# A change to a kernel

A Trainium2 kernel in raw Bass. Each change is traced through the code before it is run; then its result is given, and at the end why.

## The inputs

From the reference program:

~~~python
D_MODEL = 1024
BATCH = 1
SEQ = 256
DEPTH = 2
CTX_LEN = 256
GRID_W = 64
EPS = 1e-6
A_HEADS = 4
A_QK = 128
A_V = 256
A_WIDTH = A_HEADS * A_V
A_CHUNK = 64
F_BIAS_LO = 3.0
F_BIAS_HI = 6.0
B_HEADS = 8
B_QK = 64
B_V = 128
B_WIDTH = B_HEADS * B_V
B_QBLOCK = 128
ROPE_AXIS_DIM = B_QK // 2
ROPE_THETA = 10000.0
C_GROUPS = 4
C_GROUP_DIM = 256
C_WIDTH = C_GROUPS * C_GROUP_DIM
N_BRANCH = 3
COL_SIZES = (
    A_HEADS * A_QK, A_HEADS * A_QK, A_WIDTH, 4 * A_HEADS, A_WIDTH, A_WIDTH,
    B_HEADS * 2 * B_QK, B_HEADS * 2 * B_QK, B_WIDTH, B_WIDTH,
    C_WIDTH, C_WIDTH,
    N_BRANCH * D_MODEL,
)
D_IN = 2 * A_HEADS * A_QK + 3 * A_WIDTH + 4 * A_HEADS + 4 * B_HEADS * B_QK + 2 * B_WIDTH + 2 * C_WIDTH + N_BRANCH * D_MODEL
HEAD_DIM = 64
MEM_LEN = 256
Q_BLOCK = 128
NEG = -1e30
A_HEADS_2 = 8
A_KV_HEADS = 2
B_KV_HEADS = 2
B_WINDOW = 128
C_HEADS = 8
C_Q_RANK = 256
C_KV_RANK = 128
C_NOPE = 64
C_ROPE = 32
C_V = 64
D_HEADS = 8
D_WIN_R = 8
D_WIN_C = 16
X_HEADS = 4
def setup_inputs(seed=0):
    out = dict(first_inputs(seed))
    for name, value in second_inputs(seed + 1).items():
        if name != "x":
            out[name + "_2"] = value
    return out
def setup_inputs(seed=0):
    import zlib
    import numpy as np
    out = dict(_drawn_inputs(seed))
    spreads = {}
    factors = {'norm_w': 7.103,
     'a_norm_w': 8.0,
     'q_norm_w': 8.0,
     'k_norm_w': 8.0,
     'lambda_q1': 6.69,
     'lambda_k1': 5.162,
     'lambda_q2': 5.05,
     'lambda_k2': 6.487,
     'subln_w': 8.0,
     'g_mix_2': 3.146,
     'g_qa_2': 8.0,
     'g_ka_2': 8.0,
     'sink_b_2': 64.0,
     'g_cq_2': 8.0,
     'g_ckv_2': 8.0,
     'rpb_d_2': 4.803,
     'g_xq_2': 7.324,
     'g_mem_2': 4.435,
     'g_ffn_2': 3.16}
    for name, (base, spread) in spreads.items():
        noise = np.random.default_rng([zlib.crc32(name.encode()), seed]).standard_normal(out[name].shape)
        drawn = base * np.exp(spread * noise) if base else spread * noise
        out[name] = jnp.asarray(drawn.astype(out[name].dtype))
    for name, factor in factors.items():
        out[name] = (out[name] * factor).astype(out[name].dtype)
    return out
~~~

## The kernel

This version passes the check below. Parts that the changes do not touch are left out, as marked.

~~~python
import math
from contextlib import ExitStack
import numpy as np
import concourse.bass as bass
from concourse import mybir
F32 = mybir.dt.float32
F32R = mybir.dt.float32r
I32 = mybir.dt.int32
ALU = mybir.AluOpType
ACT = mybir.ActivationFunctionType
AX = mybir.AxisListType.X
EPS = 1e-6
# ... lines 13 to 24 left out
    def add(tag, parts, k0=0, kn=8, kind="conv"):
# ... lines 26 to 158 left out
    def wait_ge(self, signal, *events):
        if not self.real:
            return
        v = max(signal.at[event] for event in events)
        if self.seen.get(signal.name, 0) < v:
            self.seen[signal.name] = v
            self.x.wait_ge(signal.sem, v)
    def wait_own(self, signal):
        if self.real and signal.n and self.seen.get(signal.name, 0) < signal.n:
            self.seen[signal.name] = signal.n
            self.x.wait_ge(signal.sem, signal.n)
def program(nc, wpk, xin, memt, vec, tabs, tabs2, rpb, out):
# ... lines 171 to 182 left out
    with ctx:
# ... lines 184 to 187 left out
        PS = ctx.enter_context(nc.psum_tensor("PS", [128, 8, 512], F32))
# ... lines 189 to 211 left out
        pe_step = signal("pe_step")
        hi_split = signal("hi_split")
        hi_pool = signal("hi_pool")
        act_step = signal("act_step")
        lo_split = signal("lo_split")
        dve_step = signal("dve_step")
        pool_step = signal("pool_step")
# ... lines 219 to 234 left out
        rope2d, rope1d, ropec, winm = (tab(512).rearrange("p (t c) -> p t c", t=2) for _ in range(4))
        perm2, permc = tab(128), tab(128)
        assert at[0] == 140 + NT2
        def tm(off, shape):
            n = int(np.prod(shape))
            v = TM[:, off:off + n]
            if len(shape) == 2:
                v = v.rearrange("p (a b) -> p a b", a=shape[0])
            elif len(shape) == 3:
                v = v.rearrange("p (a b c) -> p a b c", a=shape[0], b=shape[1])
            return v
# ... lines 246 to 411 left out
        xk, xv, Q, K = tm(5120, [4, 256]), tm(6144, [2, 512]), tm(7168, [4, 256]), tm(8192, [2, 256])
        VV, QB, tB = tm(8704, [2, 256]), tm(9216, [4, 256]), tm(1024, [2, 256])
        kraw, sqk = tm(4608, [2, 256]), tm(1536, [256])
# ... lines 415 to 468 left out
        def tensor_program(P):
# ... lines 470 to 518 left out
            def spread(b, y, n, g, at_, *events):
                m = 128 // g
                for i in range(n // 128):
                    c = y[:, at_ + g * i:at_ + g * i + g]
                    if g == 1:
                        t = turned(bank(b)[:, 128 * i:128 * i + 128], c.to_broadcast([128, 128]))
                        continue
                    for q in range(g):
                        t = mm(bank(b)[m * q:m * q + m, 128 * i:128 * i + 128], c[:, q:q + 1].to_broadcast([128, m]), ident)
# ... lines 528 to 557 left out
            def lam(l):
# ... lines 559 to 561 left out
                mm(bank(6)[:, 0:2], one[0:64, 0:1].to_broadcast([64, 128]), small[0:64, 0:2]).then_inc(*pe_step.mark(("lam", l)))
# ... lines 563 to 599 left out
            def branch_a(l):
# ... lines 601 to 652 left out
                def columns():
                    P.wait_ge(dve_step, ("a_rc", l))
                    for d in range(2):
                        for j in range(4):
                            for q, src in enumerate((a_r[d], a_m[d])):
                                t = P.x.transpose(bank(7 - d)[:, 16 * q + 4 * j:16 * q + 4 * j + 4], src[:, 128 * j:128 * j + 128],
# ... lines 659 to 727 left out
            def merge(l, br, last):
# ... lines 729 to 737 left out
                def value(u, c, j, *events):
# ... lines 739 to 745 left out
                    proj_t(bank(2 + j % 2)[:, 0:N], u, c, 128, YB, lambda k: ((dve_step if br == "a" else pool_step), ("YB", l, br, k)), 0, 8, t0, N,
# ... lines 747 to 868 left out
            def branch_b(l):
# ... lines 870 to 882 left out
                for c in range(2):
                    t = mm(bank(6)[:, 256 + 64 * c:320 + 64 * c], vcol(("qnw", "knw")[c] + str(l))[0:64].to_broadcast([64, 128]),
# ... lines 885 to 887 left out
                for n in range(B_BASE[l]):
# ... lines 889 to 891 left out
                    if (a := B_QK[l].get(n % B_PER[l])) is not None:
                        for c, x in enumerate("qk"):
                            P.wait_ge(pool_step, ("b_ready", l, p, x, 1))
# ... lines 895 to 921 left out
            def branch_c(l):
# ... lines 923 to 925 left out
                P.wait_ge(pool_step, "half")
# ... lines 927 to 1088 left out
            def heads(stage, n_heads, qf, kf, vf, ofun, first_s, first_t, ofree, need, between=None):
                def scores(s):
                    if stage[0] == "ab" and s == 4:
                        P.wait_ge(act_step, "window")
                    for h in (2 * s, 2 * s + 1):
                        need(h)
                        P.wait_ge(*freed(stage, h - 4)) if s >= 2 else first_s(h)
                    banded = stage[0] == "ab" and s >= 4
                    for qt in range(2):
                        for h in (2 * s, 2 * s + 1):
                            t = mm(v2(s_bank(stage, h))[:, qt], qf(h, qt), kf(h), qt == 0 or not banded, not banded)
# ... lines 1100 to 1107 left out
                def denominators(p):
                    for h in (2 * p, 2 * p + 1):
                        if stage[0] == "x":
                            P.wait_ge(dve_step, (stage, "rc", h))
                        ofree(h)
                    if stage[0] == "x":
                        for h in (2 * p, 2 * p + 1):
                            for qt in range(2):
                                t = turned(y_bank(stage, h)[:, 256 + 128 * qt:384 + 128 * qt], head_rc(h, qt).to_broadcast([128, 128]))
                            t.then_inc(*pe_step.mark((stage, "den", h)))
                        return
                    P.wait_ge(pool_step, (stage, "rc_wide", p))
# ... lines 1120 to 1122 left out
                def values(p):
                    for h in (2 * p, 2 * p + 1):
                        P.wait_ge(act_step, (stage, "wt", h))
                    for kb in range(2):
                        for h in (2 * p, 2 * p + 1):
                            t = mm(ofun(h), vf(h, kb), SMT[:, h % 2, kb], kb == 0, kb == 1)
# ... lines 1129 to 1152 left out
                for s in range(n_heads // 2 + 2):
                    if between:
                        between(s)
                    if s == 1:
                        keep({"ab": 0, "cd": 3, "x": 7}[stage[0]], 0 if stage[0] == "ab" else 4)
# ... lines 1158 to 1174 left out
            def rope(key, src, n, perm, m, b, after):
                P.wait_ge(*after)
                for i in range(n):
                    t = mm(bank(b)[0:m, 256 * i:256 * i + 256], perm[0:m, 0:m], src[0:m, i])
                t.then_inc(*pe_step.mark((key, "rot")))
            def self_attention():
                hm = normed("gmix0")
                P.wait_ge(consts_in, "second")
                u = place["ab_k", 0]
                P.wait_ge(act_step, ("x_k", 0, 0))
                two(u, 0, GA, hm, "ab_k")
# ... lines 1186 to 1192 left out
                for i in range(4):
                    kind, j = divmod(i, 2)
                    u = place["ab_q", i]
                    if i >= 2:
                        P.wait_ge(dve_step, ("ab_q", i - 2))
                    elif i == 0:
                        P.wait_ge(dve_step, "ab_k")
                    else:
                        P.wait_ge(act_step, "ab_v")
                    for c in range(2):
                        proj_t(bank(j)[:, 256 * c:256 * c + 256], u, 128 * c, 128, GA, hm, 0, 8, 0, 256, ("ab_q", i),
                               *([("unit", u)] if c else []))
                        if c == 0 and i == 0:
# ... lines 1206 to 1213 stand in the diff
                        if c == 0 and i == 3:
                            P.wait_ge(act_step, ("ab_qsq", 1))
                            P.wait_ge(dve_step, ("ab_q_norm", 0))
                            sums(6, [tm(512, [512])], 512, b_ocol, 2, 0, ("ab_q_sums", 1))
# ... lines 1218 to 1236 stand in the diff
                    p, o = h % 8, 64 * (h % 2)
                    return (Q, QB)[h // 8][o:o + 64, p // 2, 128 * qt:128 * qt + 128]
                def kf(h):
                    return K[64 * (h % 2):64 * (h % 2) + 64, h // 8]
                def vf(h, kb):
                    o = 128 * (h // 8) + 64 * (h % 2)
                    return VV[:, kb, o:o + 64]
                def ofun(h):
                    return y_bank(("ab", 0), h)[64 * (h % 2):64 * (h % 2) + 64, 0:256]
                def ofree(h):
                    P.wait_ge(*((dve_step, (("ab", 0), "o", h // 2 - 2)) if h >= 4 else (act_step, ("x_v", 0, h // 2))))
                def need(h):
                    P.wait_ge(dve_step, "ab_q1_rope" if h < 8 else "ab_q3_rope")
                    P.wait_ge(act_step, "ab_v")
# ... lines 1251 to 1258 stand in the diff
                u = place["cq", 0]
                P.wait_ge(dve_step, ("dn", 0, 6))
                by_steps(0, u, 0, GB, hm, 8, "cq", ("unit", u))
                norm_sums("gmix1")
                u = place["ckv", 0]
                P.wait_ge(dve_step, ("dn", 0, 7))
                proj_t(bank(1)[:, 0:256], u, 0, 128, GB, hm, 0, 8, 0, 256, "ckv")
                norm_spread("gmix1")
                P.wait_ge(dve_step, "cq_raw")
                w, v = weights(u)
                for k in range(8):
                    for n_, (a_, b_) in enumerate(((w, GB[0]), (w, GB[1]), (v, GB[0]))):
# ... lines 1271 to 1301 left out
                for h in range(8):
# ... lines 1303 to 1306 left out
                    if h in (3, 5, 7):
# ... lines 1308 to 1310 left out
                        rope(f"qc{i}", QC[:, 2 * i:2 * i + 2], 2, permc, 96, 6 + (i + 0) % 2, (act_step, ("qc", i)))
                u = place["ukv", 0]
                P.wait_ge(dve_step, "ckv")
                for h in range(8):
                    if h == 2:
                        P.wait_ge(dve_step, "qc1_rope")
                        rope("qc3", QC[:, 6:8], 2, permc, 96, 7, (act_step, ("qc", 3)))
# ... lines 1318 to 1327 left out
                def qf(h, qt):
                    o = 64 * (h % 2)
                    return QC[0:96, h, 128 * qt:128 * qt + 128] if h < 8 else QD[o:o + 64, h % 8 // 2, 128 * qt:128 * qt + 128]
                def kf(h):
                    o = 64 * (h % 2)
                    return KC[0:96, h] if h < 8 else KD[o:o + 64, h % 8 // 2]
                def vf(h, kb):
                    return VC_[:, kb, h] if h < 8 else VD[:, kb, 64 * (h % 8):64 * (h % 8) + 64]
                def ofun(h):
                    return y_bank(("cd", 0), h)[64 * (h % 2):64 * (h % 2) + 64, 0:256]
                def ofree(h):
                    P.wait_ge(dve_step, (("cd", 0), "o", h // 2 - 2)) if h >= 4 else P.wait_ge(act_step, ("vc", 1))
                def need(h):
# ... lines 1341 to 1344 left out
                heads(("cd", 0), 16, qf, kf, vf, ofun, lambda h: None, lambda h: None, ofree, need)
# ... lines 1346 to 1349 left out
            def second_block(l):
# ... lines 1351 to 1370 left out
                def need(h):
# ... lines 1372 to 1376 left out
                def ofree(h):
                    if h >= 2:
                        P.wait_ge(act_step, (("x", l), "exp", h - 2))
                heads(("x", l), 4, lambda h, qt: Q[:, h, 128 * qt:128 * qt + 128], lambda h: x_keys(l, h),
                      lambda h, kb: x_values(l, h, kb), lambda h: bank(h)[:, 0:256],
                      lambda h: None, lambda h: None, ofree, need, last_queries)
# ... lines 1383 to 1409 left out
                for j in range(8):
                    for i in range(2):
# ... lines 1412 to 1414 left out
                        proj_halves(bank(dn_bank(j)), u, 0, MID, lambda k: (pool_step, ("mid", l, k)), 11 * i, 11,
                                    ("dn", l, j, i), ("unit", u), start=i == 0, stop=i == 1)
            P.wait_ge(consts_in, "first")
            P.wait_ge(pool_step, "constants")
# ... lines 1419 to 1462 left out
        def scalar_program(A):
# ... lines 1464 to 1510 left out
            def branch_a(l):
# ... lines 1512 to 1517 left out
                def factors_spread(h):
# ... lines 1519 to 1526 left out
                    for d in range(2):
                        A.x.dma_start(a_factor(d, h), factors_d[d, h:h + 1].to_broadcast([128, 512])).then_inc(*factors_in[h % 2].mark((l, h), by=16))
# ... lines 1529 to 1542 left out
                if l:
                    A.wait_ge(pool_step, ("m_sum", l - 1, "c", 7))
# ... lines 1545 to 1662 left out
            def merge(l, br, last):
                t0, N = lay(l)
                def gate(j):
                    A.wait_ge(projected, ("m_gate", l, br, j))
                    if j >= 3:
                        if br == "a":
                            A.wait_ge(dve_step, ("m_value", l, br, j - 3))
                        else:
                            A.wait_ge(pool_step, ("m_sum", l, br, j - 3))
# ... lines 1672 to 1675 left out
                def merged(ks):
                    for k in ks:
                        A.wait_ge(projected, ("m_gate", l, br, 7))
                        A.wait_ge(pool_step, ("m_sum", l, br, k))
# ... lines 1680 to 1752 left out
            def chunk_b(l, n):
                p, kind, t_ = b_chunk(l, n)
                i = t_ // 2
                if t_ % 2:
                    A.wait_ge(projected, ("b_" + kind, l, p, t_))
                    src = bank(b_bank(l, kind, i))
                    if kind in "qk":
# ... lines 1760 to 1765 left out
                        act(b_qn[c][:, 2 * i:2 * i + 2].rearrange("p t d -> p (t d)"), src, ACT.Square, ("b_sq", l, p, kind, i), scale=0.125)
                    elif kind == "v":
                        if p >= 2:
                            A.wait_ge(pe_step, ("b_pv", l, p - 2, 2 * B_NT[l] - 1))
                        act(b_v[p % 2][:, 2 * i:2 * i + 2].rearrange("p t a d -> p (t a d)"), src, ACT.Copy, ("b_v", l, p, i))
                    else:
                        if p >= 2:
                            A.wait_ge(dve_step, ("b_yo", l, p - 2, 1 - l))
                        act(b_z[p % 2][:, 2 * i:2 * i + 2].rearrange("p t a d -> p (t a d)"), src, ACT.Tanh, ("b_zt", l, p, i), scale=0.5)
# ... lines 1775 to 1790 left out
            def branch_c(l):
# ... lines 1792 to 1800 left out
                def gated(g):
                    A.wait_ge(pool_step, ("c_y", l, g, 1))
# ... lines 1803 to 1808 left out
                for g in range(4):
                    if g % 2 == 0:
# ... lines 1811 to 1813 left out
                        else:
                            A.wait_ge(pool_step, ("m_sum", l, "b", 7))
# ... lines 1816 to 1821 left out
                    for c in range(2):
                        A.wait_ge(projected, ("c_z", l, g, c))
                        if g > l:
                            A.wait_ge(pool_step, ("c_y", l, g - 1 - l, 1))
# ... lines 1826 to 1901 left out
            def heads(stage, n_heads, masked, scale, sink, between):
# ... lines 1903 to 1969 left out
            def self_attention():
                A.wait_ge(projected, "ab_k")
                act(sqk, bank(0)[:, 0:256], ACT.Square, "ab_ksq")
                used("ab_k", 0)
# ... lines 1974 to 1979 left out
                for i in range(4):
                    kind, j = divmod(i, 2)
                    A.wait_ge(projected, ("ab_q", i))
                    if kind == 0:
                        act(tm(512 * j, [512]), bank(j), ACT.Square, ("ab_qsq", j))
                    used("ab_q", i)
# ... lines 1986 to 1994 left out
                heads(("ab", 0), 16, lambda h: False, lambda h, qt: 0.125,
# ... lines 1996 to 2043 left out
            def second_block(l):
# ... lines 2045 to 2050 left out
                def queries(j):
                    A.wait_ge(projected, ("xq", l, j))
                    act(Q[:, 2 * j:2 * j + 2], v2(j), ACT.Copy, ("xq", l, j))
# ... lines 2054 to 2060 left out
                heads(("x", l), 4, lambda h: False, lambda h, qt: invq[:, qt:qt + 1], lambda h: None, between)
# ... lines 2062 to 2103 left out
            A.wait_ge(pool_step, "sc_zero")
# ... lines 2105 to 2151 left out
        def vector_program(D):
            def tt(o, a, b, op, *events):
                return D.x.tensor_tensor(o, a, b, op).then_inc(*dve_step.mark(*events))
# ... lines 2155 to 2158 left out
            def stt(o, a, s, b, op0, op1, *events):
                return D.x.scalar_tensor_tensor(out=o, in0=a, scalar=s, in1=b, op0=op0, op1=op1).then_inc(*dve_step.mark(*events))
# ... lines 2161 to 2183 left out
            def root(y, t, ss, *events, more=None, eps=0.0):
# ... lines 2185 to 2197 left out
                stt(t, t, -0.5 * 0.375, v, ALU.mult, ALU.mult)
                D.wait_own(dve_step)
                stt(y, t, 1.5 * 0.375, y, ALU.add, ALU.mult)
# ... lines 2201 to 2203 left out
                stt(t, t, 64 / 9, v, ALU.mult, ALU.mult)
                D.wait_own(dve_step)
                stt(t, t, -10 / 3, t, ALU.add, ALU.mult)
                D.wait_own(dve_step)
                stt(y, t, 5.0, y, ALU.add, ALU.mult, *events)
            def accumulated(total, square, first, *events):
                if first:
                    stt(total, total, EPS * 1024 / 128, square, ALU.add, ALU.add, *events)
# ... lines 2212 to 2236 left out
            def ada_turn(q):
# ... lines 2238 to 2242 left out
                tt(ada[:, l, 2 * j:2 * j + 2, :], group_sums, vcol(f"bada{l}", 2 * j, 2).unsqueeze(2).to_broadcast([128, 2, 2]), ALU.add, ("ada", q))
# ... lines 2244 to 2248 left out
            def scales(l):
                D.wait_own(dve_step)
                for c in range(2):
                    stt(s1[:, :, c], ada[:, l, 8:16, c], 1.0, vcol(f"norm{l}", 0, 8), ALU.add, ALU.mult, ("s1", l))
            def modulated1():
                D.wait_ge(pe_step, ("rstd", 1))
                for k in range(9):
# ... lines 2256 to 2260 left out
                    if k:
                        D.wait_ge(act_step, ("H", 1, k - 1))
                        for c, tg in GROUPS:
                            stt(H[1][:, k - 1, tg:tg + 256], xs[:, k - 1, tg:tg + 256], ada[:, 1, k - 1, c:c + 1],
                                H[0][:, k - 1, tg:tg + 256], ALU.add, ALU.subtract, ("H", 1, k - 1))
            def head_scales(i):
                D.wait_own(dve_step)
                stt(s1[:, 2 * i:2 * i + 2], ada[:, 0, 8 + 2 * i:10 + 2 * i], 1.0, vcol("norm0", 2 * i, 2).unsqueeze(2).to_broadcast([128, 2, 2]),
# ... lines 2269 to 2277 left out
            def branch_a(l):
# ... lines 2279 to 2285 left out
                stt(a_g[:, 1], a_gt, 0.0, a_g[:, 0], ALU.min, ALU.subtract)
# ... lines 2287 to 2312 left out
                def diagonals(h):
# ... lines 2314 to 2316 left out
                    for d in range(2):
                        for i in range(i0, 4):
                            a0 = 128 * i
                            stt(a_dirs[d][:, i, a0:a0 + 128], a_factor(d, h)[:, a0:a0 + 128], a_col(d, i, h), a_masks[d],
                                ALU.add, ALU.add, ("a_diag", l, h, d))
                diagonals(0)
                for h in range(4):
# ... lines 2324 to 2336 left out
                    def z_gate(c):
                        D.wait_ge(act_step, ("a_zt", l, h, c))
                        stt(a_z[:, c, 0:N], a_z[:, c, 0:N], 1.0, bank(c)[:, 0:N], ALU.add, ALU.mult, ("a_z", l, h, c))
# ... lines 2340 to 2345 left out
                    stt(den, den, -1.0, den, ALU.mult, ALU.max)
# ... lines 2347 to 2355 left out
                    for i in range(i0, 4):
                        d = i % 2
                        a, z = a_valid[d][i]
                        stt(a_w[i][:, a:z], a_dirs[d][:, i, a:z], a_den[:, d, i:i + 1], a_w[i][:, a:z], ALU.mult, ALU.add, ("a_w", l, h, i))
# ... lines 2360 to 2369 left out
                    stt(a_g[:, :, 0:N], a_g[:, :, 0:N], 1.0, a_z[:, :, 0:N], ALU.add, ALU.mult)
# ... lines 2371 to 2387 left out
            def outputs(l, h):
                t0, N = lay(l)
                for c in range(2):
                    D.wait_ge(pe_step, ("a_yt", l, h, c))
                    stt(a_z[:, c, 0:N], bank(4 + c)[:, 0:N], vcol(f"anw{l}", 2 * h + c), a_g[:, c, 0:N], ALU.mult, ALU.mult, ("a_y", l, h, c))
# ... lines 2393 to 2398 left out
            def merge(l, br):
                t0, N = lay(l)
                def value(j):
# ... lines 2402 to 2404 left out
                    if br == "a":
                        if l == 0 and j == 0:
                            D.wait_ge(neg_out, "all")
                        stt(Y[:, j, t0:512], sg, 1.0, bank(2 + j % 2)[:, 0:N], ALU.add, ALU.mult, ("m_value", l, br, j))
# ... lines 2409 to 2438 left out
            def merge_b(l):
# ... lines 2440 to 2445 left out
                def value(j):
# ... lines 2447 to 2449 left out
                    stt(sg, sg, 1.0, bank(value_bank(j))[:, 0:N], ALU.add, ALU.mult, ("m_value", l, "b", j))
# ... lines 2451 to 2466 left out
            def slot_b(l, n, chunk=None, unit=()):
                t0, N = lay(l)
                st = colS
                def shares(p, j):
# ... lines 2471 to 2474 left out
                    stt(st[:, 39:40], st[:, 38:39], small[:, 10 + l:11 + l], st[:, 36:37], ALU.mult, ALU.mult)
                    stt(colC[:, i:i + 1], st[:, 36:37], EPS, st[:, 36:37], ALU.mult, ALU.mult)
                    D.wait_own(dve_step)
                    stt(b_p[:, 0, 0:nk], b_p[:, 1, 0:nk], st[:, 39:40], b_p[:, 0, 0:nk], ALU.mult, ALU.add, ("b_w", l, p, j))
# ... lines 2479 to 2486 left out
                if pg := B_OUT[l].get(n):
                    heads_, events = b_out(l, *pg)
                    D.wait_ge(act_step, events[0])
                    stt(YB[1][:, heads_, t0:512], bank(6).rearrange("p (h t) -> p h t", h=1 + l), small[:, 34 + l:35 + l],
# ... lines 2491 to 2497 left out
                if pg := B_DONE[l].get(n):
# ... lines 2499 to 2503 left out
                    for i in range(4):
                        a, t_, nk = b_tile(l, 4 * g + i)
                        stt(b_yt[k][:, i], b_yt[k][:, i], small[:, 40 + i:41 + i], b_z[p % 2][:, t_, a], ALU.mult, ALU.mult, ("b_yo", l, p, g))
            def chunk_b(l, n):
                p, kind, t_ = b_chunk(l, n)
                i, i0 = t_ // 2, l
                if t_ % 2:
                    src = bank(b_bank(l, kind, i))
                    if kind in "qk":
# ... lines 2513 to 2518 left out
                        if i:
# ... lines 2520 to 2522 left out
                            for x in range(z0 // 8, 2):
                                tt(qn[x], wide(bank(b_bank(l, kind, x))), colS[:, 8 * x:8 * x + 8].unsqueeze(2).to_broadcast([128, 8, 64]),
                                   ALU.mult, ("b_norm", l, p, kind, x))
                    elif kind == "z":
                        zt = b_z[p % 2][:, 2 * i:2 * i + 2].rearrange("p t a d -> p (t a d)")
                        D.wait_ge(act_step, ("b_zt", l, p, i))
                        stt(zt, zt, 1.0, src, ALU.add, ALU.mult, ("b_z", l, p, i))
            def branch_b(l):
# ... lines 2531 to 2535 left out
                else:
                    D.wait_ge(pool_step, ("b_ready", 0, 3, "k", 1))
# ... lines 2538 to 2546 left out
            def branch_c(l):
                t0, N = lay(l)
                s0 = 0 if l == 0 else 1
                def output(g):
                    for kc in range(2):
# ... lines 2552 to 2555 left out
                        if g:
                            D.wait_ge(pool_step, ("YB", l, "c", 2 * g - 2))
# ... lines 2558 to 2573 left out
            def project_out(l):
# ... lines 2575 to 2577 left out
                for j in range(4):
                    for h in range(2):
                        k = 2 * j + h
                        D.wait_ge(projected, ("w_out", l, k))
                        for c, tg in GROUPS:
                            if tg >= t0:
                                stt(X[:, k, tg:tg + 256], bank(out_bank(l, j, h))[:, tg - t0:tg - t0 + 256], ada[:, l, 16 + k, c:c + 1],
# ... lines 2585 to 2613 left out
            def memory_low(k):
                D.wait_ge(act_step, ("mem_hi", k))
                stt(M2[1][:, k], MT[:, k], vcol("gmem0", k), M2[0][:, k], ALU.mult, ALU.subtract, ("mem_low", k))
            def head_tokens():
                for k in range(8):
# ... lines 2619 to 2621 left out
                    stt(MEM_HL[1][:, k], MEM[:, k], vcol("gmem1", k), MEM_HL[0][:, k], ALU.mult, ALU.subtract, ("head_low", k))
# ... lines 2623 to 2632 left out
            def head_keys(j):
                D.wait_ge(projected, ("mem_k", j))
                D.wait_ge(act_step, "mem_rs")
                tt(MEM[:, 2 * j:2 * j + 2], v2(j), mem_rs.unsqueeze(1).to_broadcast([128, 2, 256]), ALU.mult, ("mem_k", j))
            def low(name, k):
                if NORMED[name] is not None:
                    D.wait_ge(act_step, (name, "hi", k))
                    D.wait_own(dve_step)
                    stt(NORMED[name][1][:, k], X2[:, k], vcol(name, k), NORMED[name][0][:, k], ALU.mult, ALU.subtract, (name, k))
# ... lines 2642 to 2649 left out
            def heads(stage, n_heads, scale, mask, sink, between=None):
                def first(h):
# ... lines 2652 to 2655 left out
                    src, sc_ = Sv, scale(h)
# ... lines 2657 to 2663 left out
                    else:
                        D.x.reduce_max(mx, src, AX).then_inc(*dve_step.mark())
# ... lines 2666 to 2673 left out
                    elif sc_ is None:
                        stt(nb, mx, -1.0, invq, ALU.mult, ALU.mult, (stage, "nb", h))
                    else:
                        ts(nb, mx, -sc_, None, ALU.mult, None, (stage, "nb", h))
                def share(h):
# ... lines 2679 to 2687 left out
                    elif h >= 4:
                        D.wait_ge(pool_step, (stage, "rc_wide", h // 2 - 2))
# ... lines 2690 to 2766 left out
                    lows(3, 8)
                    used(tag, base + n_units - 1)
                    squares_of(1, 7)
                    return
                lows(4, 8)
                squares_of(4, 7)
                used(tag, base + n_units - 1)
            def rope(key, dst, src, n, table, m, b):
                D.wait_ge(pe_step, (key, "rot"))
                D.wait_own(dve_step)
                for i in range(n):
                    tt(tB[0:m, i], bank(b)[0:m, 256 * i:256 * i + 256], table[0:m, 1], ALU.mult, key + "_rot")
# ... lines 2779 to 2784 stand in the diff
                ts(kraw[:, 0], bank(0)[:, 0:256], vcol("gka"), None, ALU.mult, None)
                D.wait_ge(act_step, ("rs", "gmix0"))
                tt(kraw[:, 1], bank(0)[:, 256:512], rs2, ALU.mult, "ab_k")
                used("ab_k", 0)
                D.wait_ge(pe_step, "ab_k0_sums")
                root(colS[:, 40:44], colS[:, 48:52], bank(6)[:, 0:4], "ab_k0_root", more=eps8[:, 0:4])
                used("ab_v", 0)
                for i in range(4):
                    kind, j = divmod(i, 2)
                    xw = tm(2560 + 1024 * kind + 512 * j, [2, 256])
                    flat = xw.rearrange("p a b -> p (a b)")
                    if i == 0:
                        D.wait_ge(pe_step, "ab_k0_spread")
                        tt(kraw[:, 0], kraw[:, 0], bank(6)[:, 0:256], ALU.mult, "ab_k0_norm")
                    if i == 2:
# ... lines 2800 to 2814 stand in the diff
                        ts(flat, bank(j), vcol("gqa"), None, ALU.mult, None, ("ab_q", i))
                    else:
                        tt(xw, v2(j), rs2x2, ALU.mult, ("ab_q", i))
                    if i != 1:
                        used("ab_q", i)
# ... lines 2820 to 2830 stand in the diff
                        ts(nsink, vcol("sink", 0, 8), -1.0, None, ALU.mult, None)
                heads(("ab", 0), 16, lambda h: 0.125, lambda h: None,
                      lambda h: (h % 8) // 2 + 4 * (h % 2) if h >= 8 else None, between)
                resid(("ab", 0), "ab_out", 0, 4, 256, "gxq0")
            def latent_attention():
                D.wait_ge(act_step, "cq_sq")
                for c in range(2):
                    ts(cw[:, c], bank(0)[:, 256 * c:256 * c + 256], vcol("gcq", c), None, ALU.mult, None, "cq_raw")
                norm_root("gmix1")
                used("cq", 0)
                D.wait_own(dve_step)
                tt(invsq, inv, inv, ALU.mult)
# ... lines 2843 to 2854 left out
                for i in range(4):
                    D.wait_ge(projected, ("d_qk", i))
                    if i < 2:
                        stt(QD[:, 2 * i:2 * i + 2], v2(i), 0.125, rs2x2, ALU.mult, ALU.mult, ("d_qk", i))
# ... lines 2859 to 2871 left out
                    if i == 2:
                        D.wait_ge(pe_step, "kr_rot")
                        D.wait_own(dve_step)
                        tt(tB[64:96, 0], bank(7)[64:96, 0:256], ropec[64:96, 1], ALU.mult)
                        tt(kr[64:96, 0], kr[64:96, 0], ropec[64:96, 0], ALU.mult)
                        D.wait_own(dve_step)
                        tt(kr[64:96, 0], kr[64:96, 0], tB[64:96, 0], ALU.add, "kr_rope")
# ... lines 2879 to 2886 left out
                for i in range(3):
                    rope(f"qc{i}", QC[:, 2 * i:2 * i + 2], QC[:, 2 * i:2 * i + 2], 2, ropec, 96, 6 + i % 2)
                rope("qc3", QC[:, 6:8], QC[:, 6:8], 2, ropec, 96, 7)
# ... lines 2890 to 2893 left out
                heads(("cd", 0), 16, lambda h: 96.0 ** -0.5 if h < 8 else 0.125,
                      lambda h: BB[:, :, h % 8].rearrange("p q r k -> p q (r k)") if h >= 8 else None, lambda h: None, between)
                resid(("cd", 0), "cd_out", 0, 4, 256, "gxq1")
            def second_block(l):
# ... lines 2898 to 2916 left out
                heads(("x", l), 4, lambda h: None, lambda h: None, lambda h: None, lambda s: used_part("x_q", 2 * l + 1, s))
# ... lines 2918 to 2922 left out
                def scaled(j):
                    D.wait_ge(act_step, ("gu_low", l, j))
                    if j >= 4:
                        D.wait_ge(pool_step, ("mid", l, j - 4))
# ... lines 2927 to 3003 left out
            for k in range(0, 8, 2):
                tt(n_x[:, k:k + 2], X2[:, k:k + 2], bank(6)[:, 0:256].unsqueeze(1).to_broadcast([128, 2, 256]), ALU.mult, ("out", k + 1))
        def pool_program(G):
            def tt(o, a, b, op, *events):
                return G.x.tensor_tensor(o, a, b, op).then_inc(*pool_step.mark(*events))
            def merge(l, br):
                t0, N = lay(l)
                def total(j):
                    sg = TMG[:, 512 * (j % 3):512 * (j % 3) + N]
                    G.wait_ge(dve_step, ("m_value", l, br, j))
# ... lines 3014 to 3020 left out
            def merge_b(l):
                t0, N = lay(l)
                for j in range(8):
                    G.wait_ge(dve_step, ("m_value", l, "b", j))
                    tt(Y[:, j, t0:512], Y[:, j, t0:512], B_GATES[j][:, 0:N], ALU.add, ("m_sum", l, "b", j))
            def branch_b(l):
                G.wait_ge(rest_in, "all")
                if l == 0:
                    for t in range(2):
                        G.x.tensor_copy(CS[:, t, 512:641], CS[:, t, 0:129]).then_inc(*pool_step.mark())
                        G.x.tensor_copy(CS[:, t, 641:768], CS[:, t, 257:384]).then_inc(*pool_step.mark("half"))
                G.wait_own(pool_step)
                G.wait_ge(dve_step, ("b_tables", l))
# ... lines 3034 to 3039 left out
                for n in range(1, B_BASE[l] + 1):
                    p, kind, t_ = b_chunk(l, n - 1)
                    if kind in "qk" and t_ == 3:
                        c = "qk".index(kind)
                        ones = lambda x, m: x.unsqueeze(1).to_broadcast([128, m, 64])
                        if kind == "k" or l == 0:
                            G.wait_ge(dve_step, ("b_norm", l, p, kind, 0))
                            x = b_qn[c][:, 0:2].rearrange("p t (g d) -> p (t g) d", d=64)
                            tt(x, x, ones(b_w[:, c], 8), ALU.mult)
                        G.wait_ge(dve_step, ("b_norm", l, p, kind, 1))
                        G.wait_own(pool_step)
                        for t in range(2):
                            x = b_qn[c][:, 2 + t].rearrange("p (g s d) -> p g s d", g=4, s=2)
                            m2 = b_m2[:, t].rearrange("p (g s d) -> p g s d", g=4, s=2)
                            sines = b_tab[:, c, 1, t].rearrange("p (s d) -> p s d", s=2).unsqueeze(1).to_broadcast([128, 4, 2, 32])
                            tt(m2, x[:, :, ::-1], sines, ALU.mult)
                        G.wait_own(pool_step)
# ... lines 3057 to 3059 left out
                        G.wait_own(pool_step)
                        tt(b_qn[c][:, 2:4], b_qn[c][:, 2:4], b_m2, ALU.add, ("b_ready", l, p, kind, 1))
            def branch_c(l):
                t0, N = lay(l)
                def product(g):
                    for kc in range(2):
                        G.wait_ge(act_step, ("c_z", l, g, kc))
                        G.wait_ge(dve_step, ("c_even", l, g, kc))
                        tt(c_y[:, kc, 0:N], c_y[:, kc, 0:N], c_gate(l, g, kc), ALU.mult, ("c_y", l, g, kc))
                def gated(g):
                    G.wait_ge(act_step, ("YB", l, "c", 2 * g))
                    G.wait_own(pool_step)
                    tt(YB[1][:, 2 * g:2 * g + 2, t0:512], c_y[:, :, 0:N], YB[0][:, 2 * g:2 * g + 2, t0:512], ALU.subtract,
                       ("YB", l, "c", 2 * g), ("YB", l, "c", 2 * g + 1))
                for g in range(4):
                    if g:
                        product(g - 1)
                    if g:
                        gated(g - 1)
                product(3)
                gated(3)
            def rope(key, src, n, table, m):
# ... lines 3082 to 3087 stand in the diff
                a, z = (0, c) if part == 0 else (c, n)
                G.wait_ge(raw_in[r], u)
                G.wait_ge(projected, ("unit", place[tag, j]))
                G.x.tensor_copy(wh[:, t, a:z], raw[:, r, a:z]).then_inc(*hi_pool.mark((u, part)))
# ... lines 3092 to 3106 stand in the diff
                    rope("qc3", QC[:, 6:8], 2, ropec, 96)
                stage = stage_of(l)
                def rc_wide(p):
                    G.wait_ge(dve_step, (stage, "rc", 2 * p + 1))
                    if p >= 2:
                        G.wait_ge(pe_step, (stage, "den", 2 * p - 4))
                    G.x.tensor_copy(pair_rc[p % 2].rearrange("p q (h c) -> p q h c", h=2),
                                    pair_roots(p).unsqueeze(3).to_broadcast([128, 2, 2, 64])).then_inc(*pool_step.mark((stage, "rc_wide", p)))
                def parts(i):
                    G.wait_ge(dve_step, (stage, "o", i))
                    G.x.tensor_copy(Y2[0][:, i], y_sb[:, i % 2]).then_inc(*pool_step.mark((stage, "hi", i)))
                    G.wait_own(pool_step)
# ... lines 3119 to 3128 left out
                def mid(j):
                    G.wait_ge(act_step, ("mid", l, j))
# ... lines 3131 to 3135 left out
            for o, v in ((o1024, 1 / 1024), (o128, 1 / 128), (o256, 1 / 256), (one, 1.0)):
                G.x.memset(o, v).then_inc(*pool_step.mark("constants"))
            G.x.memset(sc[:], 0.0).then_inc(*pool_step.mark("sc_zero"))
            G.wait_ge(act_step, ("ada_row", NADA - 1))
            G.x.memset(Y[:], NEG).then_inc(*pool_step.mark("neg"))
# ... lines 3141 to 3151 left out
        def sync_program(S):
# ... lines 3153 to 3183 left out
            for u in range(len(units)):
# ... lines 3185 to 3194 left out
                if u == place["a_o", 0]:
                    S.wait_ge(pool_step, "neg")
# ... lines 3197 to 3204 left out
                if u == place["ab_q", 0]:
# ... lines 3206 to 3223 left out
        signals = [projected, pe_step, hi_split, hi_pool, act_step, lo_split, dve_step, pool_step, *raw_in, *first_in,
# ... lines 3225 to 3250 left out
def tables():
# ... lines 3252 to 3269 left out
    for t in range(2):
        r = slice(128 * t, 128 * t + 128)
# ... lines 3272 to 3284 left out
        P = np.zeros((128, 128))
# ... lines 3286 to 3309 left out
def kernel(**inputs):
# ... lines 3311 to 3315 left out
    for at, src in ((0, 0), (32, 8), (64, 4), (96, 12)):
        wg[:, :, at:at + 4] = ins["w_in"][:, :, 2048 + src:2052 + src]
        bif[:, at:at + 4] = ins["b_if"][:, src:src + 4]
# ... lines 3319 to 3323 left out
    src = dict(ins, w_gate=wg, w_out_ab_p=ins["w_out_ab_2"][:, rows])
    units = plan_units()
    wpk = np.zeros((len(units), 128, 2048), np.float32)
    for u, (tag, kind, k0, kn, parts) in enumerate(units):
        c = sum(len(p[2]) for p in parts)
        dst = wpk[u, :, 0:kn * c].reshape(128, kn, c)
        a = 0
        for name, l, cols in parts:
            w = src[name][l][128 * k0:128 * (k0 + kn)]
            w = w[:, cols.start:cols.stop] if isinstance(cols, range) else w[:, cols]
            dst[:, :, a:a + len(cols)] = w.reshape(kn, 128, len(cols)).transpose(1, 0, 2)
# ... lines 3335 to 3369 left out
~~~

## The check

Each version is built for the chip and then run in the instruction-level simulator with its race detector on. The run must end, and the outputs must be finite and agree with the reference within bounds. A version can fail by a data race, a semaphore race, a deadlock, NaN or inf, wrong values, a read of memory that it has not written, or a refusal by the build. The simulator fills memory that was never written with NaN and refuses most reads of bytes that still belong to an earlier tile.

## Change 1, to the kernel above

~~~diff
--- before.py
+++ after.py
@@ -1206,8 +1206,7 @@
                             P.wait_ge(dve_step, "ab_k0_root")
                             spread(6, colS[:, 40:44], 256, 2, 0, "ab_k0_spread")
                         if c == 0 and i == 1:
-                            rope("ab_k0", kraw[:, 0:1], 1, perm2, 128, 7, (dve_step, "ab_k0_norm"))
-                            rope("ab_k1", kraw[:, 1:2], 1, perm2, 128, 5, (dve_step, "ab_k"))
+                            P.wait_ge(dve_step, "ab_k0_norm")
                         if c == 0 and i == 2:
                             P.wait_ge(dve_step, ("ab_q_root", 0))
                             spread(6, colS[:, 40:48], 512, 2, 0, ("ab_q_spread", 0))
@@ -1218,19 +1217,11 @@
                     if i == 1:
                         P.wait_ge(act_step, ("ab_qsq", 0))
                         sums(6, [tm(0, [512])], 512, b_ocol, 2, 0, ("ab_q_sums", 0))
-                    if i == 2:
-                        rope("ab_q0", tm(2560, [2, 256]), 2, perm2, 128, 4, (dve_step, ("ab_q_norm", 0)))
                 P.wait_ge(dve_step, ("ab_q_root", 1))
                 spread(6, colS[:, 40:48], 512, 2, 0, ("ab_q_spread", 1))
                 P.wait_ge(dve_step, ("ab_q", 2))
                 for half in range(2):
                     memory(2, half, 0)
-                P.wait_ge(dve_step, "ab_k0_rope")
-                rope("ab_q1", tm(3072, [2, 256]), 2, perm2, 128, 7, (dve_step, ("ab_q_norm", 1)))
-                P.wait_ge(dve_step, "ab_k1_rope")
-                rope("ab_q2", tm(3584, [2, 256]), 2, perm2, 128, 5, (dve_step, ("ab_q", 2)))
-                P.wait_ge(dve_step, "ab_q0_rope")
-                rope("ab_q3", tm(4096, [2, 256]), 2, perm2, 128, 4, (dve_step, ("ab_q", 3)))
                 P.wait_ge(dve_step, ("ab_q", 3))
                 memory(3, 0, 1)
                 def qf(h, qt):
@@ -1251,8 +1242,7 @@
                 def last_values(s):
                     if s == 0:
                         memory(3, 1, 1)
-                heads(("ab", 0), 16, qf, kf, vf, ofun, lambda h: None,
-                      lambda h: P.wait_ge(dve_step, ("ab_q3_rope", "ab_q2_rope")[h]), ofree, need, last_values)
+                heads(("ab", 0), 16, qf, kf, vf, ofun, lambda h: None, lambda h: None, ofree, need, last_values)
                 resid(("ab", 0), "ab_out", 4, 8, 256, lambda b: (dve_step, (("ab", 0), "o", 6 + b)))
             def latent_attention():
                 hm = normed("gmix1")
@@ -2779,6 +2769,15 @@
                     D.wait_own(dve_step)
                     D.wait_ge(pool_step, (key, i))
                     tt(dst[0:m, i], src[0:m, i], tB[0:m, i], ALU.add, key + "_rope")
+            def turned_halves(key, dst, src, n, table):
+                D.wait_own(dve_step)
+                for b in range(4):
+                    o, i = slice(32 * b, 32 * b + 32), slice(32 * (b ^ 1), 32 * (b ^ 1) + 32)
+                    sines = table[i, 1].unsqueeze(1).to_broadcast([32, n, 256])
+                    stt(tB[o, 0:n], src[i, 0:n], 1.0 if b % 2 else -1.0, sines, ALU.mult, ALU.mult)
+                D.wait_own(dve_step)
+                D.wait_ge(pool_step, key)
+                tt(dst[:, 0:n], dst[:, 0:n], tB[:, 0:n], ALU.add, key + "_rope")
             def self_attention():
                 D.wait_ge(consts_in, "second")
                 D.wait_ge(act_step, "ab_ksq")
@@ -2800,15 +2799,15 @@
                         D.wait_ge(pe_step, ("ab_q_sums", 0))
                         root(colS[:, 40:48], colS[:, 48:56], bank(6)[:, 0:8], ("ab_q_root", 0), more=eps8)
                         used("ab_q", 1)
-                        rope("ab_k0", K[:, 0:1], kraw[:, 0:1], 1, rope2d, 128, 7)
+                        turned_halves("ab_k0", K[:, 0:1], kraw[:, 0:1], 1, rope2d)
                         D.wait_ge(pe_step, ("ab_q_spread", 0))
                         x0 = tm(2560, [512])
                         tt(x0, x0, bank(6), ALU.mult, ("ab_q_norm", 0))
-                        rope("ab_k1", K[:, 1:2], kraw[:, 1:2], 1, rope1d, 128, 5)
+                        turned_halves("ab_k1", K[:, 1:2], kraw[:, 1:2], 1, rope1d)
                     if i == 3:
                         D.wait_ge(pe_step, ("ab_q_sums", 1))
                         root(colS[:, 40:48], colS[:, 48:56], bank(6)[:, 0:8], ("ab_q_root", 1), more=eps8)
-                        rope("ab_q0", Q[:, 0:2], tm(2560, [2, 256]), 2, rope2d, 128, 4)
+                        turned_halves("ab_q0", Q[:, 0:2], tm(2560, [2, 256]), 2, rope2d)
                     D.wait_ge(projected, ("ab_q", i))
                     if kind == 0:
                         D.wait_ge(act_step, ("ab_qsq", j))
@@ -2820,11 +2819,12 @@
                 D.wait_ge(pe_step, ("ab_q_spread", 1))
                 x1 = tm(3072, [512])
                 tt(x1, x1, bank(6), ALU.mult, ("ab_q_norm", 1))
-                rope("ab_q1", Q[:, 2:4], tm(3072, [2, 256]), 2, rope2d, 128, 7)
-                rope("ab_q2", QB[:, 0:2], tm(3584, [2, 256]), 2, rope1d, 128, 5)
+                turned_halves("ab_q1", Q[:, 2:4], tm(3072, [2, 256]), 2, rope2d)
                 def between(s):
                     if s == 0:
-                        rope("ab_q3", QB[:, 2:4], tm(4096, [2, 256]), 2, rope1d, 128, 4)
+                        turned_halves("ab_q2", QB[:, 0:2], tm(3584, [2, 256]), 2, rope1d)
+                    if s == 1:
+                        turned_halves("ab_q3", QB[:, 2:4], tm(4096, [2, 256]), 2, rope1d)
                     if 1 <= s <= 4:
                         used_part("x_v", (s - 1) // 2, (s - 1) % 2, hi_pool)
                     if s == 2:
@@ -3082,6 +3082,9 @@
                 G.wait_ge(pe_step, (key, "rot"))
                 for i in range(n):
                     tt(src[0:m, i], src[0:m, i], table[0:m, 0], ALU.mult, (key, i))
+            def cosines(key, dst, src, n, table, after):
+                G.wait_ge(dve_step, after)
+                tt(dst, src, table[:, 0].unsqueeze(1).to_broadcast([128, n, 256]), ALU.mult, key)
             def weight_high(tag, j, part):
                 u = unit_after(place[tag, j])
                 n, c, t, r = words[u], cut_of(u), slot(u), ring_slot(u)
@@ -3092,15 +3095,12 @@
             def second_block(l):
                 if l == 0:
                     G.wait_ge(consts_in, "second")
-                    for i in range(4):
-                        if i == 2:
-                            rope("ab_k0", kraw[:, 0:1], 1, rope2d, 128)
-                            rope("ab_k1", kraw[:, 1:2], 1, rope1d, 128)
-                        if i == 3:
-                            rope("ab_q0", tm(2560, [2, 256]), 2, rope2d, 128)
-                    rope("ab_q1", tm(3072, [2, 256]), 2, rope2d, 128)
+                    cosines("ab_k0", K[:, 0:1], kraw[:, 0:1], 1, rope2d, "ab_k0_norm")
+                    cosines("ab_k1", K[:, 1:2], kraw[:, 1:2], 1, rope1d, "ab_k")
+                    cosines("ab_q0", Q[:, 0:2], tm(2560, [2, 256]), 2, rope2d, ("ab_q_norm", 0))
+                    cosines("ab_q1", Q[:, 2:4], tm(3072, [2, 256]), 2, rope2d, ("ab_q_norm", 1))
                     for j in range(2):
-                        rope(f"ab_q{2 + j}", tm(3584 + 512 * j, [2, 256]), 2, rope1d, 128)
+                        cosines(f"ab_q{2 + j}", QB[:, 2 * j:2 * j + 2], tm(3584 + 512 * j, [2, 256]), 2, rope1d, ("ab_q", 2 + j))
                 else:
                     for i in range(3):
                         rope(f"qc{i}", QC[:, 2 * i:2 * i + 2], 2, ropec, 96)
~~~

### Trace

1. The diff, in order.
- PE, i == 1: the ropes of ab_k0 (bank 7) and ab_k1 (bank 5) go; a wait on `"ab_k0_norm"` stays.
- PE, i == 2 and after: the ropes of ab_q0 (bank 4), q1 (7), q2 (5) and q3 (4) go, with waits on `ab_q_norm` 0 and 1, `ab_k0_rope`, `ab_k1_rope` and `ab_q0_rope`.
- PE heads: `first_t` no longer waits for `ab_q3_rope` and `ab_q2_rope`.
- DVE: new `turned_halves` over tB, src, table and dst; q2 moves to between(0) and q3 to between(1).
- Pool: new `cosines` writes K, Q and QB; the in-place products on src go.

2. Shapes in `turned_halves`. tB is [128,2,256]. With n = 1, `tB[o, 0:1]`, `src[i, 0:1]` and the broadcast sines are each [32,1,256]; with n = 2 they are [32,2,256]. For b = 0, o = 0:32 and i = 32:64. For b = 1 they swap. For b = 2, o = 64:96 and i = 96:128. For b = 3, o = 96:128 and i = 64:96. All 128 partitions of tB are written before the add.

3. Are the operands legal? Both SBUF tensor inputs start on quadrant b^1. The Trainium skill's VectorE page makes two SBUF inputs on different quadrants the hang and refusal case; that does not occur here. The output starts on quadrant b, which by that page only holds the instruction. In the final add, both inputs and the output start at partition 0. Every step is through dim 0. Pool touches only SBUF: kraw, xw, K, Q, QB and tables. Legal.

4. Does the arithmetic match the rotation? Output block 0 is -src[32:64]·sin[32:64], and block 1 is +src[0:32]·sin[0:32]. The old form was perm2ᵀ·src times sin at the output partition. They agree if perm2 pairs d with d+32 inside each 64-row head with a minus on the first half, and if sines repeat across the halves unsigned. The lines that fill perm2 and the tables are left out. The shown lines give partial support: the same perm2 serves rope2d and rope1d, so one pairing fits both, and the first block's b_qn flip reverses two halves of 32. The point stays open, with no printed contradiction.

5. DVE order within `turned_halves`. The first `D.wait_own(dve_step)` makes normed kraw or xw complete, and earlier reads of tB complete. Four writes to disjoint partitions of tB need no wait between them. A second wait_own comes before the add reads tB. `D.wait_ge(pool_step, key)` precedes the read of dst. Across calls, tB is rewritten only after the next wait_own, which covers the previous add. Closed.

6. Pool order. `cosines("ab_k0")` waits for `"ab_k0_norm"`, the in-place product on kraw[:,0]. ab_k1 waits `"ab_k"`, marked by the write of kraw[:,1]. q0 and q1 wait for `("ab_q_norm", 0)` and `1`; q2 and q3 wait for `("ab_q", 2)` and `3`, the tt writes of xw. Sources are 2560, 3072, 3584 and 4096; kraw is 4608..5120. Pool and DVE both only read src, so they may overlap in time. The destinations differ: K 8192, Q 7168, QB 9216. Each mark has its own key, matching the DVE wait.

7. Could Pool write K or Q too early, over an older reader? K's first write comes after ab_k0_norm, which follows the PE sums, the root and the spread, so the block's projections are under way. The previous DVE write of K came only a root later. Earlier tenants of TM are in left-out lines; nothing printed reads 7168..10240 in that window.

8. Bank 6 without the ropes. The sums at i = 1 follow the retained wait on ab_k0_norm, the last read of the k0 spread. The spread at i = 2 waits for root 0. The sums at i == 3 wait on `("ab_q_norm", 0)`, still printed, so the removed rope's wait is repeated there. The second spread waits for root 1. The last read, ab_q_norm 1, precedes `"ab_q1_rope"`, which `need(h)` demands before scores for h < 8. Closed.

9. Do the memory projections lose a guard? `memory(2, half, 0)` follows the wait on ("ab_q", 2), the reader of bank 0; `memory(3, 0, 1)` follows ("ab_q", 3), the reader of bank 1. Reading the last argument as the bank, this matches `ofree`, which waits x_v 0 and 1. These waits remain. Banks 4, 5 and 7 lose only rope traffic: in banks 4 and 5 the old ropes were the users that the `first_t` waits protected, and both readers and writers are gone together. Older users had to be clear before those earlier ropes.

10. Do the scores see finished operands? For heads 0..7, `ab_q1_rope` comes after ab_k0_rope, ab_k1_rope and ab_q0_rope in the DVE queue, each closed by wait_own. Heads 8..15 wait `ab_q3_rope`, marked after q2's. QB and K[:,1] are covered.

11. Could moving q3 to between(1) deadlock? PE asks for it at s = 4, h = 8. DVE at s = 1 needs Pool's ab_q3, which needs only ("ab_q", 3), marked before heads. Pool issues all six cosines before rc_wide. No cycle.

12. Does between(1) meet a head buffer? tB 1024..1536 and xw 4096..4608 are now used after stage 0 may have begun. The addresses of the exponent and y buffers are left out, so an overlap there cannot be followed. Old q3 also ran inside between(0), yet one stage earlier. This is the residual risk.

13. Weighing. The DVE, Pool and PSUM orders close on every printed line. What remains is the unseen pairing and sign of perm2, and TM overlap at s = 1. The riskiest new access is DVE's in-place add on Pool's product, closed by `D.wait_ge(pool_step, key)`. The forecast is a pass, with wrong values or a race as the lesser possibilities.

Verdict before the run: it passes the check (chance of passing: 73 in 100).

### Result

The version passed the check. It also gave the right result on a Trainium2 chip.

## Why change 1 passed

A near version failed with a data race:

~~~text
PsumBankConflict: PSUM bank conflict (core 0): PE WRITE(PS) and the earlier DVE READ(PS) both use PSUM bank 6, partitions 0-31, and nothing orders them: the earlier instruction is DVE instruction #1725 and engine PE is only synchronized with DVE instructions through #1724.
Prior Instruction I-21799 : DVE TensorTensor wait:S[pe_step]>=362 out=[dt.float32@TM_set+4608:[[10240, 128], [1, 256]]] in=[dt.float32@TM_set+4608:[[10240, 128], [1, 256]], dt.float32@PS_set+3072:[[4096, 128], [1, 256]]] op=AluOpType.mult  update:S[dve_step]++1
[cut]
~~~

From that version to this one:

~~~diff
--- before.py
+++ after.py
@@ -1206,4 +1206,6 @@
                             P.wait_ge(dve_step, "ab_k0_root")
                             spread(6, colS[:, 40:44], 256, 2, 0, "ab_k0_spread")
+                        if c == 0 and i == 1:
+                            P.wait_ge(dve_step, "ab_k0_norm")
                         if c == 0 and i == 2:
                             P.wait_ge(dve_step, ("ab_q_root", 0))
~~~

The place where this could most easily break is PSUM bank 6. DVE reads the key spread there in `tt(kraw[:, 0], kraw[:, 0], bank(6)[:, 0:256], ALU.mult, "ab_k0_norm")`, and PE next writes the same bank with `sums(6, [tm(0, [512])], ...)` at i == 1. Before the change, the ab_k0 rope carried the order, because its last argument was `(dve_step, "ab_k0_norm")`. The change deletes that rope but keeps a bare `P.wait_ge(dve_step, "ab_k0_norm")` ahead of the sums.

The near version differs only by lacking those two lines. Its message names a DVE multiply at TM offset 4608, which is kraw, reading PS+3072, where bank 6 starts (6 × 512). PE had synchronized with DVE only through #1724, and the read is #1725. The message does not name the PE write; likely it is the sums at i == 1.

The deciding rule is the PSUM page's: two engines must not touch one bank and quadrant at once, so the access needs a semaphore guard. The simulator enforces it. The other half also holds: the rotation by 32-row blocks keeps both SBUF inputs of each `stt` on one quadrant, and Pool's product into K, Q or QB is awaited through `key`.

The trace in hindsight. The forecast was right. Step 8 decided it: it names the retained wait as the last read of the key spread before the sums, which is exactly the line the near version lacks. No printed line makes a step false. Step 7's "The previous DVE write of K came only a root later" holds when read as the version before the change: there the first write of K was the final add of `rope("ab_k0", K[:, 0:1], ...)` at i == 2, after root 0. Steps 4, 7, 9 and 12 rested on left-out lines (perm2 and tables, earlier TM tenants, `memory`, head buffers). The pass on the simulator and the right result on the chip settle the sign and pairing doubt for these inputs and show no harm from the overlaps feared.

To carry over. When a removed PE step carried a wait on a DVE read of a PSUM bank, find the next PE write to that bank and the wait that still orders it after the read.
